# Third expert-weight buffer in the staging area: layout by gate and up matrix, first load of each layer split in two, counter expressions tidied

A Trainium2 kernel in raw Bass, reviewed for correctness before it was run.

## The reference

~~~python
import jax, jax.numpy as jnp
from jax import lax
import numpy as np
D_MODEL = 1024
BATCH = 1
SEQ = 256
DEPTH = 2
MEM_LEN = 256
HEAD_DIM = 64
POOL_WINDOWS = (2, 4, 8, 16)
POOL_WIDTH = D_MODEL // 4
POOL_GROUP = POOL_WIDTH // len(POOL_WINDOWS)
DSA_HEADS = 8
DSA_WIDTH = DSA_HEADS * HEAD_DIM
DSA_PATTERNS = ((128, 1), (512, 4), (2048, 16))
DSA_BLOCK = 128
MEM_HEADS = 4
MEM_WIDTH = MEM_HEADS * HEAD_DIM
MIX_WIDTH = POOL_WIDTH + DSA_WIDTH + MEM_WIDTH
IN_WIDTH = POOL_WIDTH + 3 * DSA_WIDTH + MEM_WIDTH
SPLITS = (POOL_WIDTH, POOL_WIDTH + DSA_WIDTH, POOL_WIDTH + 2 * DSA_WIDTH, POOL_WIDTH + 3 * DSA_WIDTH)
ROPE_THETA = 500000.0
ROT_DIM = HEAD_DIM // 4
N_EXPERTS = 64
TOP_K = 8
N_GROUPS = 8
TOPK_GROUPS = 4
D_EXPERT = 256
D_SHARED = 256
ROUTED_SCALE = 2.5
MOE_BLOCK = 128
LN_EPS = 1e-5
DEEPNORM_ALPHA = (2 * DEPTH) ** 0.25
DEEPNORM_BETA = (8 * DEPTH) ** -0.25
kernel_name = "hybrid_pool_dilated_mem_moe_deepnorm"
F32 = jnp.float32
def layer_norm(x, g, b):
    xf = x.astype(F32)
    mu = xf.mean(-1, keepdims=True)
    var = jnp.square(xf - mu).mean(-1, keepdims=True)
    return ((xf - mu) * lax.rsqrt(var + LN_EPS) * g.astype(F32) + b.astype(F32)).astype(x.dtype)
def rope_tables(S):
    pos = jnp.arange(S, dtype=F32)
    inv = ROPE_THETA ** (-jnp.arange(0, ROT_DIM, 2, dtype=F32) / ROT_DIM)
    ang = pos[:, None] * inv[None, :]
    return jnp.cos(ang), jnp.sin(ang)
def partial_rotary(x, cos, sin):
    half = ROT_DIM // 2
    xr = x[..., :ROT_DIM].astype(F32)
    x1, x2 = xr[..., :half], xr[..., half:]
    c, s = cos[None, :, None, :], sin[None, :, None, :]
    rot = jnp.concatenate([x1 * c - x2 * s, x2 * c + x1 * s], axis=-1).astype(x.dtype)
    return jnp.concatenate([rot, x[..., ROT_DIM:]], axis=-1)
def multiscale_pool(u, w_pool, pool_scale):
    B, S, _ = u.shape
    grp = u.astype(F32).reshape(B, S, len(POOL_WINDOWS), POOL_GROUP)
    csum = jnp.cumsum(grp, axis=1)
    t = jnp.arange(S)
    outs = []
    for g, w in enumerate(POOL_WINDOWS):
        cg = csum[:, :, g]
        lag = jnp.pad(cg, ((0, 0), (w, 0), (0, 0)))[:, :S]
        cnt = jnp.minimum(t + 1, w).astype(F32)[None, :, None]
        outs.append((cg - lag) / cnt - grp[:, :, g])
    pooled = jnp.stack(outs, axis=2).astype(u.dtype)
    mixed = jnp.einsum('bsgc,gcd->bsgd', pooled, w_pool)
    return mixed.reshape(B, S, POOL_WIDTH) * pool_scale
def dilated_window_branch(q, k, v, dilation, lookback):
    B, S, H, Dh = q.shape
    L = S // dilation
    nb = -(-L // DSA_BLOCK)
    Lp = nb * DSA_BLOCK
    def split(a):
        a = a.reshape(B, L, dilation, H, Dh)
        return jnp.pad(a, ((0, 0), (0, Lp - L), (0, 0), (0, 0), (0, 0)))
    def band(a):
        a = jnp.pad(split(a), ((0, 0), (DSA_BLOCK, 0), (0, 0), (0, 0), (0, 0)))
        a = a.reshape(B, nb + 1, DSA_BLOCK, dilation, H, Dh)
        return jnp.concatenate([a[:, :-1], a[:, 1:]], axis=2)
    qs = split(q).reshape(B, nb, DSA_BLOCK, dilation, H, Dh).astype(F32)
    kb, vb = band(k).astype(F32), band(v).astype(F32)
    s = jnp.einsum('bnqrhd,bnkrhd->bnrhqk', qs, kb) * (Dh ** -0.5)
    qi = jnp.arange(DSA_BLOCK)[:, None]
    kj = jnp.arange(2 * DSA_BLOCK)[None, :]
    diff = qi + DSA_BLOCK - kj
    key_row = (jnp.arange(nb)[:, None, None] - 1) * DSA_BLOCK + kj[None]
    valid = ((diff >= 0) & (diff <= lookback))[None] & (key_row >= 0)
    s = jnp.where(valid[None, :, None, None], s, -jnp.inf)
    m = s.max(-1, keepdims=True)
    p = jnp.exp(s - m)
    den = p.sum(-1, keepdims=True)
    o = jnp.einsum('bnrhqk,bnkrhd->bnqrhd', p / den, vb)
    lse = (m + jnp.log(den))[..., 0]
    o = o.reshape(B, Lp, dilation, H, Dh)[:, :L].reshape(B, S, H, Dh)
    lse = lse.transpose(0, 1, 4, 2, 3).reshape(B, Lp, dilation, H)[:, :L].reshape(B, S, H)
    return o, lse
def dilated_attention(q, k, v):
    outs, lses = [], []
    for window, dilation in DSA_PATTERNS:
        o, lse = dilated_window_branch(q, k, v, dilation, window // dilation)
        outs.append(o)
        lses.append(lse)
    wts = jax.nn.softmax(jnp.stack(lses, axis=0), axis=0)
    return jnp.einsum('pbsh,pbshd->bshd', wts, jnp.stack(outs, axis=0))
def memory_attention(q, k, v):
    s = jnp.einsum('bshd,bmhd->bhsm', q.astype(F32), k.astype(F32)) * (HEAD_DIM ** -0.5)
    p = jax.nn.softmax(s, axis=-1)
    return jnp.einsum('bhsm,bmhd->bshd', p, v.astype(F32))
def hybrid_mixer(x, mem, w_in, w_pool, pool_scale, w_mem_kv, w_out, cos, sin):
    B, S, _ = x.shape
    h = x @ w_in
    u, q, k, v, qm = jnp.split(h, list(SPLITS), axis=-1)
    heads = lambda a: a.reshape(a.shape[0], a.shape[1], -1, HEAD_DIM)
    q = partial_rotary(heads(q), cos, sin)
    k = partial_rotary(heads(k), cos, sin)
    y_pool = multiscale_pool(u, w_pool, pool_scale)
    y_dsa = dilated_attention(q, k, heads(v)).astype(x.dtype).reshape(B, S, DSA_WIDTH)
    km, vm = jnp.split(mem @ w_mem_kv, 2, axis=-1)
    y_mem = memory_attention(heads(qm), heads(km), heads(vm)).astype(x.dtype).reshape(B, S, MEM_WIDTH)
    return jnp.concatenate([y_pool, y_dsa, y_mem], axis=-1) @ w_out
def swiglu(x, wg, wu, wd):
    return (jax.nn.silu(x @ wg) * (x @ wu)) @ wd
def route(xf, w_router, router_bias):
    N = xf.shape[0]
    scores = jax.nn.sigmoid((xf @ w_router).astype(F32))
    biased = scores + router_bias.astype(F32)
    grp_score = lax.top_k(biased.reshape(N, N_GROUPS, -1), 2)[0].sum(-1)
    _, grp_idx = lax.top_k(grp_score, TOPK_GROUPS)
    grp_mask = jax.nn.one_hot(grp_idx, N_GROUPS, dtype=F32).sum(-2) > 0
    expert_mask = jnp.repeat(grp_mask, N_EXPERTS // N_GROUPS, axis=-1)
    _, top_idx = lax.top_k(jnp.where(expert_mask, biased, -jnp.inf), TOP_K)
    top_w = jnp.take_along_axis(scores, top_idx, axis=-1)
    top_w = top_w / top_w.sum(-1, keepdims=True) * ROUTED_SCALE
    return top_idx, top_w
def routed_experts(xf, top_idx, top_w, w_gate, w_up, w_down):
    N, D = xf.shape
    A = N * TOP_K
    e_flat = top_idx.reshape(A)
    tok_flat = jnp.repeat(jnp.arange(N, dtype=jnp.int32), TOP_K)
    order = jnp.argsort(e_flat)
    e_sorted, tok_sorted = e_flat[order], tok_flat[order]
    w_sorted = top_w.reshape(A)[order]
    counts = jnp.bincount(e_flat, length=N_EXPERTS)
    padded = (counts + MOE_BLOCK - 1) // MOE_BLOCK * MOE_BLOCK
    pend = jnp.cumsum(padded)
    pstart = pend - padded
    start = jnp.cumsum(counts) - counts
    dest = pstart[e_sorted] + jnp.arange(A) - start[e_sorted]
    n_blocks = -(-A // MOE_BLOCK) + N_EXPERTS
    rows_tok = jnp.zeros((n_blocks * MOE_BLOCK,), jnp.int32).at[dest].set(tok_sorted)
    block_e = jnp.minimum(jnp.searchsorted(pend, jnp.arange(n_blocks) * MOE_BLOCK, side='right'), N_EXPERTS - 1)
    xb = xf[rows_tok].reshape(n_blocks, MOE_BLOCK, D)
    def expert_block(args):
        xblk, e = args
        return swiglu(xblk, w_gate[e], w_up[e], w_down[e])
    yb = lax.map(expert_block, (xb, block_e)).reshape(n_blocks * MOE_BLOCK, D)
    contrib = yb[dest] * w_sorted[:, None].astype(yb.dtype)
    return jax.ops.segment_sum(contrib, tok_sorted, num_segments=N)
def moe_ffn(x, w_router, router_bias, w_gate, w_up, w_down, ws_gate, ws_up, ws_down):
    B, S, D = x.shape
    xf = x.reshape(B * S, D)
    top_idx, top_w = route(xf, w_router, router_bias)
    y = routed_experts(xf, top_idx, top_w, w_gate, w_up, w_down) + swiglu(xf, ws_gate, ws_up, ws_down)
    return y.reshape(B, S, D)
def setup_inputs(seed: int = 0) -> dict:
    key = jax.random.key(seed)
    ks = jax.random.split(key, 20)
    nrm = lambda k, shape, scale: jax.random.normal(k, shape, F32) * scale
    L, D, E = DEPTH, D_MODEL, N_EXPERTS
    return {
        "x": nrm(ks[0], (BATCH, SEQ, D), 1.0),
        "mem": nrm(ks[1], (BATCH, MEM_LEN, D), 1.0),
        "w_in": nrm(ks[2], (L, D, IN_WIDTH), D ** -0.5),
        "w_pool": nrm(ks[3], (L, len(POOL_WINDOWS), POOL_GROUP, POOL_GROUP), POOL_GROUP ** -0.5),
        "pool_scale": 1.0 + nrm(ks[4], (L, POOL_WIDTH), 0.1),
        "w_mem_kv": nrm(ks[5], (L, D, 2 * MEM_WIDTH), D ** -0.5),
        "w_out": nrm(ks[6], (L, MIX_WIDTH, D), MIX_WIDTH ** -0.5 * DEEPNORM_BETA),
        "ln1_g": 1.0 + nrm(ks[7], (L, D), 0.02),
        "ln1_b": nrm(ks[8], (L, D), 0.02),
        "w_router": nrm(ks[9], (L, D, E), D ** -0.5),
        "router_bias": nrm(ks[10], (L, E), 0.01),
        "w_gate": nrm(ks[11], (L, E, D, D_EXPERT), D ** -0.5),
        "w_up": nrm(ks[12], (L, E, D, D_EXPERT), D ** -0.5),
        "w_down": nrm(ks[13], (L, E, D_EXPERT, D), D_EXPERT ** -0.5 * DEEPNORM_BETA),
        "ws_gate": nrm(ks[14], (L, D, D_SHARED), D ** -0.5),
        "ws_up": nrm(ks[15], (L, D, D_SHARED), D ** -0.5),
        "ws_down": nrm(ks[16], (L, D_SHARED, D), D_SHARED ** -0.5 * DEEPNORM_BETA),
        "ln2_g": 1.0 + nrm(ks[17], (L, D), 0.02),
        "ln2_b": nrm(ks[18], (L, D), 0.02),
    }
def reference(x, mem, w_in, w_pool, pool_scale, w_mem_kv, w_out, ln1_g, ln1_b, w_router, router_bias,
              w_gate, w_up, w_down, ws_gate, ws_up, ws_down, ln2_g, ln2_b):
    cos, sin = rope_tables(x.shape[1])
    for l in range(DEPTH):
        mix = hybrid_mixer(x, mem, w_in[l], w_pool[l], pool_scale[l], w_mem_kv[l], w_out[l], cos, sin)
        x = layer_norm(DEEPNORM_ALPHA * x + mix, ln1_g[l], ln1_b[l])
        ffn = moe_ffn(x, w_router[l], router_bias[l], w_gate[l], w_up[l], w_down[l],
                      ws_gate[l], ws_up[l], ws_down[l])
        x = layer_norm(DEEPNORM_ALPHA * x + ffn, ln2_g[l], ln2_b[l])
    return x
_drawn_inputs = setup_inputs
def setup_inputs(seed=0):
    import zlib
    import numpy as np
    out = dict(_drawn_inputs(seed))
    spreads = {}
    factors = {}
    for name, (base, spread) in spreads.items():
        noise = np.random.default_rng([zlib.crc32(name.encode()), seed]).standard_normal(out[name].shape)
        drawn = base * np.exp(spread * noise) if base else spread * noise
        out[name] = __import__('jax').numpy.asarray(drawn.astype(out[name].dtype))
    for name, factor in factors.items():
        out[name] = (out[name] * factor).astype(out[name].dtype)
    return out
~~~

## The kernel before

This version passed the check below.

Parts that the change does not touch are left out, as marked.

~~~python
from contextlib import ExitStack
import numpy as np
import concourse.bass as bass
from concourse import mybir
F32 = mybir.dt.float32
BF16 = mybir.dt.bfloat16
I32 = mybir.dt.int32
ALU = mybir.AluOpType
ACT = mybir.ActivationFunctionType
AX = mybir.AxisListType
P = 128
DEPTH, D, S = 2, 1024, 256
NT = S // P
KD = D // P
HD = 64
DSA_HEADS, MEM_HEADS = 8, 4
SCALE = HD ** -0.5
WINDOWS = (2, 4, 8, 16)
PATTERNS = ((128, 1), (512, 4), (2048, 16))
ROT = HD // 4
POOL_W = D // 4
E, TOPK, GROUPS, TOP_GROUPS = 64, 8, 8, 4
F = 256
KF = F // P
SLOTS = 64
PAIRS = E // 2
PAIR_STEP = 6
PEELED = PAIRS % PAIR_STEP
USES = [len(range(g, PAIRS, 3)) for g in range(3)]
ROUNDS = S // SLOTS
ROUTED_SCALE = 2.5
ALPHA = float((2 * DEPTH) ** 0.25)
EPS = 1e-5
BIG = 1e30
GONE = -3e38
CONSTS = {}
# ... lines 37 to 41 left out
NCONST = _at
def constants():
# ... lines 44 to 71 left out
        d = qi - kj
        m += (d >= 0) & (d % dil == 0) & (d // dil <= window // dil)
    m = np.concatenate([m[:P, :P], m[P:]], axis=1)
    put("mult", m)
    put("bias", np.where(m > 0, 0.0, -BIG))
    s = np.arange(S)
    pool = np.zeros((S, len(WINDOWS), S), np.float32)
    for n, w in enumerate(WINDOWS):
        inside = (qi <= s[None]) & (qi > s[None] - w)
        pool[:, n] = inside / np.minimum(s + 1, w)[None] - (qi == s[None])
    pool = pool.reshape(NT, P, -1).transpose(1, 0, 2).reshape(P, -1)
    return c, np.ascontiguousarray(pool.astype(np.float32))
UNITS = DSA_HEADS + MEM_HEADS
FILLS = ([(f"memT{g}", 4 + g) for g in range(4)] + [("kmT", 4), ("vm", 5)]
         + [(f"xTa{g}", g) for g in range(4)]
         + [(f"{a}{i}", (2 if a == "raw" else 6) + i % 2) for i in range(4) for a in ("raw", "rot")]
         + [("v0", 0), ("v1", 1)])
for _u in range(UNITS):
    FILLS += [(f"s{_u}", 4 + _u % 2)]
    FILLS += {0: [("u", 2)], 2: [("qm", 3)], 4: [("pooled", 2)], 5: [("pmix", 3)],
              6: [("wo0", 2)], 7: [("wo1", 3)]}.get(_u, [])
    FILLS += [(f"pT{_u}", 6 + _u % 2)]
    if _u % 2:
        FILLS += [(f"o{_u // 2}", (_u // 2) % 2)]
FILLS += [("wo2", 4), ("xTb0", 6), ("xTb1", 7), ("wo3", 5), ("logit0", 2), ("sh0", 4), ("xTb2", 0), ("xTb3", 1)]
FILLS += [("logit1", 3), ("sh1", 5), ("cum", 2), ("shT", 6)]
FILLS += [(f"acc{i}", i) for i in range(4)]
PER_BANK = [sum(b == n for _, b in FILLS) for n in range(8)]
BANK_OF = dict(FILLS)
ORDER = {name: sum(b == bank for _, b in FILLS[:i]) for i, (name, bank) in enumerate(FILLS)}
CHUNKS = ["mem", "kv", "q", "k", "v", "uqm", "wo0", "wo1", "sgu", "sd"]
LAST_USE = ["memT3", "vm", "raw1", "raw3", "v1", "qm", "wo2", "wo3", "sh1", "acc3"]
NCH = len(CHUNKS)
DVE_LINKS = 77
def build(nc, x, mem, w_in, w_pool, pool_scale, w_mem_kv, w_out, ln1_g, ln1_b, w_router,
          router_bias, w_gate, w_up, w_down, ws_gate, ws_up, ws_down, ln2_g, ln2_b,
          consts, pool_mat, out):
    with ExitStack() as ctx:
        def sb(name, shape, dt=F32):
            return ctx.enter_context(nc.sbuf_tensor(name, shape, dt))
        def sem(name):
            return ctx.enter_context(nc.semaphore(name))
        bank = [ctx.enter_context(nc.psum_tensor(f"bank{i}", [P, 512], F32)) for i in range(8)]
        acc = bank[0:4]
        G, H, Y = bank[4], bank[5], bank[6:8]
        gu = sb("gu", [P, 2, 2, 2, KD, F])
        dn = sb("dn", [P, 2, 2, KF, D])
        stage = sb("stage", [P, 2, KD * 512])
        xs = sb("xs", [P, NT, D])
        xT = sb("xT", [P, KD, S])
        cst = sb("cst", [P, NCONST])
        r8 = sb("r8", [P, 2048])
        small = sb("small", [P, 64])
        identb = sb("identb", [P, P], BF16)
        beforeb = sb("beforeb", [P, P], BF16)
        onesb = sb("onesb", [P, P], BF16)
        wr = sb("wr", [P, KD, E])
        rb = sb("rb", [P, E])
        wp = sb("wp", [P, 2, HD])
        psc = sb("psc", [P, 2])
        epst = sb("epst", [P, 1])
        scratch = sb("scratch", [P, 10752])
        off = [0]
        def part(n, dt=F32):
            v = scratch[:, off[0]:off[0] + n]
            off[0] += n
            assert off[0] <= 10752, off[0]
            return v if dt == F32 else v.bitcast(dt)
        qkT = part(8 * S).rearrange("p (c s) -> p c s", s=S)
        vv = part(NT * 512).rearrange("p (t n) -> p t n", t=NT)
# ... lines 142 to 150 left out
        memT = mixT
        off[0] = 0
        xsp = part(NT * 3 * D // 2, BF16).rearrange("p (t s d) -> p t s d", t=NT, s=3)
        xres = part(NT * D).rearrange("p (t d) -> p t d", t=NT)
        ysp = part(3 * D // 2, BF16).rearrange("p (s d) -> p s d", s=3)
        xg = part(KD * P).rearrange("p (k c) -> p k c", k=KD)
        hh = part(2 * F).rearrange("p (t n) -> p t n", t=NT)
        hT = part(2 * F)
        sg = part(2 * F).rearrange("p (t n) -> p t n", t=NT)
        sel = part(NT * P // 2, BF16).rearrange("p (t c) -> p t c", t=NT)
        selT = part(2 * S // 2, BF16).rearrange("p (b s) -> p b s", b=2)
        pos = part(NT * E)
        w3 = part(NT * E * 3 // 2, BF16).rearrange("p (t e s) -> p t e s", t=NT, s=3)
        off[0] = NT * 3 * D // 2 + NT * D
        sig = part(NT * E)
        biased = part(NT * E)
        masked = part(NT * E)
        chosen = part(NT * E)
        wts = part(NT * E)
        wres = part(NT * E)
        chosenb = part(NT * E // 2, BF16)
        g8 = part(NT * GROUPS * 8)
        gs = part(NT * GROUPS)
        cmp1 = part(GROUPS * GROUPS)
        cmp2 = part(GROUPS * GROUPS)
        rank = part(NT * GROUPS)
        gneg = part(NT * GROUPS)
        top = part(NT * 8)
        assert off[0] <= NT * 3 * D // 2 + NT * D + 3 * D // 2
        counts_i = sb("counts_i", [P, 1], I32)
        yres = xres[:, 0, :]
        GU = [gu[:, 0], gu[:, 1],
              stage[:].rearrange("p h (g k n) -> p h g k n", g=2, k=KD)]
        def cc(name):
            return cst[:, CONSTS[name][0]:CONSTS[name][1]]
        ident = cc("ident")
        mem_sb = stage[:, 0, 0:2 * D].rearrange("p (t d) -> p t d", t=2)
        pool_sb = r8[:].rearrange("p (t g s) -> p t g s", t=NT, g=len(WINDOWS))
        prob = raw
        lng, lnb = r8[:, 0:D], r8[:, D:2 * D]
        mx = [small[:, 0:2], small[:, 2:4]]
        negm = [small[:, 4:6], small[:, 6:8]]
        den = [small[:, 8:10], small[:, 10:12]]
        rden = [small[:, 12:14], small[:, 14:16]]
        mv = small[:, 16:20].rearrange("p (t n) -> p t n", t=NT)
        std = small[:, 20:22]
        rstd = small[:, 22:24]
        stats = small[:, 24:48].rearrange("p (t h n) -> p t h n", t=NT, h=2)
        wsum = small[:, 48:50]
        wrec = small[:, 50:52]
        wslot = small[:, 52:54]
        cntf = small[:, 54:55]
        full = [sem(f"bank{i}_full") for i in range(8)]
        read = [sem(f"bank{i}_read") for i in range(8)]
        const_in = sem("const_in")
        carried = sem("carried")
        x_in = sem("x_in")
        setup_done = sem("setup_done")
        small_in = sem("small_in")
        pool_in = sem("pool_in")
        ln_in = sem("ln_in")
        chunk_in = [sem(f"chunk_in{i}") for i in range(2)]
        x_ready = sem("x_ready")
        qk_sb = sem("qk_sb")
        negm_rd = sem("negm_rd")
# ... lines 216 to 228 left out
        class Pass:
            def __init__(self, tag, per_layer):
                self.per_layer = per_layer
                self.sel_rd = sem(f"{tag}_sel_rd")
                self.g_full = sem(f"{tag}_g_full")
                self.g_sb = sem(f"{tag}_g_sb")
                self.selT_ps = sem(f"{tag}_selT_ps")
                self.selT_sb = sem(f"{tag}_selT_sb")
# ... lines 237 to 255 left out
        block = ctx.enter_context(nc.Block())
        def stand_alone(eng):
            eng.sem_inc(carried, 1)
        def x_at(l, i, t):
            return x_ready, 4 * l + 2 * i + t + 2
        def x_before(l):
            return x_ready, 4 * l + 1
        def full_at(l, name):
            b = BANK_OF[name]
            return full[b], l * PER_BANK[b] + ORDER[name] + 1
# ... lines 266 to 268 left out
        def free_at(l, name):
            b = BANK_OF[name]
            return read[b], l * PER_BANK[b] + ORDER[name] + 1
        def pairs_of_pass(eng, base, body, start=0):
            for q in range(start, PEELED):
                body(base + q, q, q % 3, q % 2, q // 3, q == 0, False)
            with eng.Fori(0, (PAIRS - PEELED) // PAIR_STEP - 1) as i:
                for j in range(PEELED, PEELED + PAIR_STEP):
                    body(base + PAIR_STEP * i + j, PAIR_STEP * i + j, j % 3, j % 2, PAIR_STEP // 3 * i + j // 3,
                         False, False)
            for q in range(PAIRS - PAIR_STEP, PAIRS):
                body(base + q, q, q % 3, q % 2, q // 3, False, q == PAIRS - 1)
        def passes(eng, l, run, skipped):
            run(main, l, None)
            eng.wait_ge(route_rd, l + 1)
            stand_alone(eng)
            cnt = eng.value_load(counts_i[0:1, 0:1], min_val=0, max_val=S)
            with eng.If(cnt > SLOTS):
                eng.wait_ge(main.comb, l * PAIRS + PAIRS)
                stand_alone(eng)
                with eng.Fori(0, ROUNDS - 1) as r:
                    run(more, l * (ROUNDS - 1) + r, l * (ROUNDS - 1) + r)
# ... lines 291 to 295 left out
        def _(sp):
# ... lines 297 to 305 left out
            dv = w_down.rearrange("l (r e) (p k) n -> (l r) p e (k n)", e=2, k=KF)
            def chunk(l, c):
                half = c % 2
                if c >= 2:
                    sp.wait_ge(*full_at(l, LAST_USE[c - 2]))
                dst = stage[:, half, :].rearrange("p (k n) -> p k n", k=KD)
                name = CHUNKS[c]
                stand_alone(sp)
                s_in = chunk_in[half]
                if name == "sgu":
                    sp.dma_start(dst[:, :, 0:256], sgv[l]).then_inc(s_in, 16)
                    sp.dma_start(dst[:, :, 256:512], suv[l]).then_inc(s_in, 16)
                elif name == "mem":
                    for t in range(2):
                        sp.dma_start(mem_sb[:, t, :], mem[0, t * P:(t + 1) * P, :]).then_inc(s_in, 16)
                elif name == "uqm":
                    for j, at in ((0, 0), (1, POOL_W + 3 * 512)):
                        sp.dma_start(dst[:, :, j * 256:(j + 1) * 256], win[l][:, :, at:at + 256]).then_inc(s_in, 16)
                else:
                    if name == "kv":
                        src = kvv[l]
                    elif name in ("q", "k", "v"):
                        at = POOL_W + 512 * "qkv".index(name)
                        src = win[l][:, :, at:at + 512]
                    elif name in ("wo0", "wo1"):
                        at = 512 * int(name[2])
                        src = wov[l][:, :, at:at + 512]
                    else:
                        src, dst = sdv[l], stage[:, half, 0:KF * D].rearrange("p (k n) -> p k n", k=KF)
                    cut = src.shape[1] // 2
                    sp.dma_start(dst[:, 0:cut], src[:, 0:cut]).then_inc(s_in, 16)
                    sp.dma_start(dst[:, cut:], src[:, cut:]).then_inc(s_in, 16)
            def load_gu(ps, l, q, g, n_free):
                if n_free is not None:
                    sp.wait_ge(ps.h_full, n_free)
                for j, src in ((0, gv), (1, uv)):
                    sp.dma_start(GU[g][:, :, j, :, :].rearrange("p e k n -> p e (k n)"), src[l * PAIRS + q])\
                        .then_inc(ps.w_in[0][g], 16)
            def load_dn(ps, l, q, b, n_free):
                if n_free is not None:
                    sp.wait_ge(ps.y_full, 2 * n_free)
                sp.dma_start(dn[:, b].rearrange("p e k n -> p e (k n)"), dv[l * PAIRS + q]).then_inc(ps.w_in[1][b], 16)
            with sp.Fori(0, DEPTH) as l:
                chunk(l, 0)
                chunk(l, 1)
                sp.wait_ge(*x_before(l))
                chunk(l, 2)
                chunk(l, 3)
                sp.dma_start(wr[:], w_router.rearrange("l (p k) e -> l p k e", k=KD)[l]).then_inc(small_in, 16)
                sp.dma_start(rb[:], router_bias.rearrange("l (o e) -> l o e", o=1)[l].to_broadcast([P, E])).then_inc(small_in, 16)
                for g2 in range(2):
                    sp.dma_start(wp[64 * g2:64 * g2 + 64], w_pool.rearrange("l (j h) c d -> l h c j d", h=2)[l, g2]).then_inc(small_in, 16)
                sp.dma_start(psc[:], pool_scale.rearrange("l (j p) -> l p j", p=P)[l], allow_slow_non_contiguous=True).then_inc(small_in, 16)
                sp.dma_start(r8[:], pool_mat).then_inc(pool_in, 16)
                for c in range(4, 6):
                    chunk(l, c)
                load_gu(main, l, 0, 0, None)
                load_dn(main, l, 0, 0, None)
                chunk(l, 6)
                chunk(l, 7)
                load_gu(main, l, 1, 1, None)
                load_dn(main, l, 1, 1, None)
                sp.wait_ge(*full_at(l, "pooled"))
                sp.dma_start(lng, ln1_g.rearrange("l (o d) -> l o d", o=1)[l].to_broadcast([P, D])).then_inc(ln_in, 16)
                sp.dma_start(lnb, ln1_b.rearrange("l (o d) -> l o d", o=1)[l].to_broadcast([P, D])).then_inc(ln_in, 16)
                chunk(l, 8)
                chunk(l, 9)
                sp.wait_ge(*x_at(l, 0, NT - 1))
                sp.dma_start(lng, ln2_g.rearrange("l (o d) -> l o d", o=1)[l].to_broadcast([P, D])).then_inc(ln_in, 16)
                sp.dma_start(lnb, ln2_b.rearrange("l (o d) -> l o d", o=1)[l].to_broadcast([P, D])).then_inc(ln_in, 16)
                def run(ps, turn, round_):
                    base = turn * PAIRS
                    if round_ is not None:
                        for q in range(2):
                            load_gu(ps, l, q, q, None)
                            load_dn(ps, l, q, q, None)
                    else:
                        sp.wait_ge(*full_at(l, "acc3"))
                        stand_alone(sp)
                    load_gu(ps, l, 2, 2, None)
                    def body(n, q, g, b, use, first, last):
                        if not last:
                            load_gu(ps, l, q + 1, (g + 1) % 3, n - 1)
                        load_dn(ps, l, q, b, n - 1)
                    pairs_of_pass(sp, base, body, start=PEELED)
                    if round_ is not None:
                        sp.wait_ge(ps.comb, base + PAIRS)
                        stand_alone(sp)
                def skipped(n):
                    for g in range(3):
                        sp.sem_inc(mgu_in[g], n // PAIRS * USES[g] * 32)
                    for b in range(2):
                        sp.sem_inc(mdn_in[b], n * 8)
                passes(sp, l, run, skipped)
            for t in range(NT):
                sp.wait_ge(*x_at(DEPTH - 1, 1, t))
                sp.dma_start(out[0, t * P:(t + 1) * P, :], xs[:, t, :]).then_inc(out_done, 16)
            sp.wait_ge(out_done, 16 * NT)
        @block.tensor
        def _(pe):
            pe.wait_ge(const_in, 16)
            pe.wait_ge(setup_done, 1)
            layer = [None]
            def fill(l, name):
                pe.wait_ge(*free_at(l, name))
                return bank[BANK_OF[name]]
            def filled(l, name, ins):
                ins.then_inc(full[BANK_OF[name]], 1)
            def chunk_wait(l, c):
                pe.wait_ge(chunk_in[c % 2], l * (32 * NCH // 2) + 32 * (c // 2 + 1))
            def transposes(l, tag, src, tile_ready):
                for t in range(NT):
                    for w in tile_ready(t):
                        pe.wait_ge(*w)
                    for g in range(4):
                        o = fill(l, f"{tag}{g}") if t == 0 else bank[BANK_OF[f"{tag}{g}"]]
                        for kk in range(2):
                            m = pe.transpose(o[:, kk * S + t * P:kk * S + t * P + P], src[:, t, 2 * g + kk::KD], ident)
                        if t == NT - 1:
                            filled(l, f"{tag}{g}", m)
            def gather(ps, n, half, g_free):
                for w in g_free:
                    pe.wait_ge(*w)
                for kk in range(4):
                    k = 4 * half + kk
                    for j in range(3 * NT):
                        t, s = j // 3, j % 3
                        m = pe.matmul(G[:, kk * P:(kk + 1) * P], xsp[:, t, s, k::KD], sel[:, t, :],
                                      start=j == 0, stop=j == 3 * NT - 1)
                m.then_inc(ps.g_full, 1)
            def turn_sel(ps, n, q):
                pe.wait_ge(ps.g_sb, 2 * n + 2)
                gb = G[:].bitcast(BF16)
                for t in range(NT):
                    pe.transpose(gb[:, t * P:(t + 1) * P], sel[:, t, :], identb[:])
                for t in range(NT):
                    wq = w3[:, t].rearrange("p (r e) s -> p r (e s)", e=2)
                    m = pe.matmul(G[:, 256:262], sel[:, t, :], wq[:, q, :],
                                  start=t == 0, stop=t == NT - 1)
                m.then_inc(ps.selT_ps, 1)
            def combine(ps, n, b):
                pe.wait_ge(ps.lo_rd, 2 * n + 2)
                for t in range(NT):
                    for half in range(2):
                        for s in range(3):
                            m = pe.matmul(acc[2 * t + half][:, :], selT[:, b, t * P:(t + 1) * P],
                                          ysp[:, s, half * 512:(half + 1) * 512],
                                          start=False, stop=False, skip_group_check=True)
                m.then_inc(ps.comb, 1)
            def shared_turn(l):
                o = fill(l, "shT")
                for t in range(NT):
                    pe.wait_ge(*read_at(l, f"sh{t}"))
                    for kc in range(KF):
                        m = pe.transpose(o[:, (2 * t + kc) * P:(2 * t + kc + 1) * P], hh[:, t, kc::KF], ident)
                filled(l, "shT", m)
            def shared_down(l):
                pe.wait_ge(*read_at(l, "shT"))
                chunk_wait(l, 9)
                wd = stage[:, 1, 0:KF * D].rearrange("p (k n) -> p k n", k=KF)
                for t in range(NT):
                    for half in range(2):
                        name = f"acc{2 * t + half}"
                        o = fill(l, name)
                        for kc in range(KF):
                            m = pe.matmul(o[:, :], hT[:, (2 * t + kc) * P:(2 * t + kc + 1) * P],
                                          wd[:, kc, half * 512:(half + 1) * 512],
                                          start=kc == 0, stop=kc == KF - 1, skip_group_check=True)
                        filled(l, name, m)
            def run(ps, turn, round_):
                base = turn * PAIRS
                n0 = base
                if round_ is None:
                    pe.wait_ge(*read_at(layer[0], "sh0"))
                pe.wait_ge(ps.sel_rd, n0 + 1)
                gather(ps, n0, 0, [])
                if round_ is None:
                    shared_turn(layer[0])
                gather(ps, n0, 1, [(ps.g_sb, 2 * n0 + 1)])
                if round_ is None:
                    shared_down(layer[0])
                turn_sel(ps, n0, 0)
                def body(n, q, g, b, use, first, last):
                    pe.wait_ge(ps.g_sb, 2 * n + 2)
                    pe.wait_ge(ps.w_in[0][g], (turn * USES[g] + use) * 32 + 32)
                    if not first:
                        pe.wait_ge(ps.hT_sb, n)
                    for k in range(KD):
                        for a in range(2):
                            m = pe.matmul(H[64 * a:64 * a + 64, :], xg[:, k, 64 * a:64 * a + 64],
                                          GU[g][:, a, :, k, :], start=k == 0, stop=k == KD - 1)
                    m.then_inc(ps.h_full, 1)
                    if not last:
                        pe.wait_ge(ps.sel_rd, n + 2)
                        gather(ps, n + 1, 0, [(ps.selT_sb, n + 1)])
                    if not first:
                        combine(ps, n - 1, 1 - b)
                    pe.wait_ge(ps.h_rd, n + 1)
                    for kc in range(KF):
                        m = pe.transpose(H[:, kc * P:(kc + 1) * P], hh[:, 0, kc::KF], ident)
                    m.then_inc(ps.hT_ps, 1)
                    if not last:
                        gather(ps, n + 1, 1, [(ps.g_sb, 2 * n + 3)])
                    pe.wait_ge(ps.w_in[1][b], (n - b) * 8 + 16)
                    pe.wait_ge(ps.hT_sb, n + 1)
                    for half in range(2):
                        if not first:
                            pe.wait_ge(ps.res_rd, 2 * n - 1 + half)
                        for kc in range(KF):
                            for a in range(2):
                                m = pe.matmul(Y[half][64 * a:64 * a + 64, :],
                                              hT[:, kc * P + 64 * a:kc * P + 64 * a + 64],
                                              dn[:, b, a, kc, half * 512:(half + 1) * 512],
                                              start=kc == 0, stop=kc == KF - 1)
                        m.then_inc(ps.y_full, 1)
                    if not last:
                        turn_sel(ps, n + 1, q + 1)
                pairs_of_pass(pe, base, body)
                combine(ps, base + PAIRS - 1, 1)
            def skipped(n):
                for s_, k in ((more.g_full, 2), (more.selT_ps, 1), (more.h_full, 1), (more.hT_ps, 1),
                              (more.y_full, 2), (more.comb, 1)):
                    pe.sem_inc(s_, n * k)
            with pe.Fori(0, DEPTH) as l:
# ... lines 530 to 537 left out
                W = [stage[:, h, :].rearrange("p (k n) -> p k n", k=KD) for h in range(2)]
# ... lines 539 to 550 left out
                pe.wait_ge(x_in, 16)
                transposes(l, "xTa", xs, lambda t: [x_before(l)] if t == 0 else [])
                for g in range(4):
                    pe.wait_ge(*read_at(l, f"xTa{g}"))
# ... lines 555 to 608 left out
                def pool_channels():
                    pe.wait_ge(*read_at(l, "pooled"))
                    pe.wait_ge(small_in, 80 * l + 80)
                    o = fill(l, "pmix")
                    stand_alone(pe)
                    for g in range(4):
                        h0 = 64 * (g % 2)
# ... lines 616 to 618 left out
                def project(i, ks):
# ... lines 620 to 624 left out
                    for k in ks:
                        pe.wait_ge(*read_at(l, "pmix" if k < 2 else f"o{k - 2}"))
                        m = pe.matmul(o[:, :], mixT[:, k, t * P:(t + 1) * P], W[half][:, k, :],
                                      start=k == 0, stop=k == KD - 1, skip_group_check=True)
# ... lines 629 to 638 left out
                def scores(u):
# ... lines 640 to 643 left out
                    if u < DSA_HEADS:
                        q, k = qkT[h0:h0 + 64, c, :], qkT[h0:h0 + 64, 4 + c, :]
                        pe.matmul(o[:, 0:P], q[:, 0:P], k[:, 0:P], start=True, stop=True)
                        m = pe.matmul(o[:, P:3 * P], q[:, P:S], k, start=True, stop=True)
                    else:
                        c -= 4
                        for t in range(NT):
# ... lines 651 to 653 left out
                def turn_probs(u):
                    o = fill(l, f"pT{u}")
                    pe.wait_ge(p_rd, UNITS * l + u + 1)
                    src = (0, 1, 2) if u < DSA_HEADS else (0, 2, 1, 3)
                    for j, s_ in enumerate(src):
                        m = pe.transpose(o[:, j * P:(j + 1) * P], prob[:, u % 2, s_ * P:(s_ + 1) * P], ident)
                    filled(l, f"pT{u}", m)
                def outputs(u):
# ... lines 662 to 667 left out
                    if u < DSA_HEADS:
                        pe.matmul(o[h0:h0 + 64, 0:S], vv[:, 0, 64 * u:64 * u + 64], pt[:, 0:S], start=True, stop=False)
                        m = pe.matmul(o[h0:h0 + 64, P:S], vv[:, 1, 64 * u:64 * u + 64], pt[:, S:S + P], start=False, stop=True)
                    else:
                        h = u - DSA_HEADS
                        for t in range(2):
# ... lines 674 to 737 left out
        def _(act):
            act.wait_ge(chunk_in[0], 32)
            act.dma_start(xs[:], x[0].rearrange("(t p) d -> p t d", p=P)).then_inc(x_in, 16)
            act.wait_ge(setup_done, 1)
            def copy(out_, in_, **kw):
                return act.activation(out_, in_, ACT.Copy, **kw)
            def take(l, name):
                act.wait_ge(*full_at(l, name))
                return bank[BANK_OF[name]]
            def evac(l, name, dst):
                copy(dst, take(l, name)[:, :]).then_inc(read[BANK_OF[name]], 1)
            def run(ps, turn, round_):
                base = turn * PAIRS
                def g_half(n, half):
                    act.wait_ge(ps.g_full, 2 * n + half + 1)
                    copy(xg[:, 4 * half:4 * half + 4, :].rearrange("p k c -> p (k c)"), G[:, :]).then_inc(ps.g_sb, 1)
                g_half(base, 0)
                g_half(base, 1)
                def body(n, q, g, b, use, first, last):
                    act.wait_ge(ps.h_full, n + 1)
                    act.activation(sg[:, 0, :], H[:, 0:F], ACT.Silu).then_inc(ps.silu_rd, 1)
                    if not last:
                        g_half(n + 1, 0)
                        g_half(n + 1, 1)
# ... lines 762 to 766 left out
                    for half in range(2):
                        act.wait_ge(ps.res_rd, 2 * n + half + 1)
                        copy(ysp[:, 1, half * 512:(half + 1) * 512], yres[:, half * 512:(half + 1) * 512])\
                            .then_inc(ps.mid_rd, 1)
                pairs_of_pass(act, base, body)
            def skipped(n):
                for s_, k in ((more.g_sb, 2), (more.silu_rd, 1), (more.hi_rd, 2), (more.mid_rd, 2)):
                    act.sem_inc(s_, n * k)
            with act.Fori(0, DEPTH) as l:
# ... lines 776 to 787 left out
                def exps(u):
                    act.wait_ge(negm_rd, UNITS * l + u + 1)
                    if u < DSA_HEADS:
# ... lines 791 to 793 left out
                        m.then_inc(exp_rd, 1)
                    else:
                        if u >= 2:
                            act.wait_ge(*full_at(l, f"pT{u - 2}"))
                        s_ = take(l, f"s{u}")
                        for t in range(NT):
# ... lines 800 to 803 left out
                def turned(u):
                    w = 3 * P if u < DSA_HEADS else 4 * P
                    if u >= 2:
                        act.wait_ge(*full_at(l, f"o{(u - 2) // 2}"))
                    s_ = take(l, f"pT{u}")
                    copy(pT[:, u % 2, 0:w], s_[:, 0:w]).then_inc(read[BANK_OF[f"pT{u}"]], 1)
# ... lines 810 to 827 left out
                def split(t, part):
                    if part == 0:
                        act.wait_ge(*x_at(l, 0, t))
                        copy(xsp[:, t, 0, :], xs[:, t, :]).then_inc(split_hi, 1)
                    else:
                        act.wait_ge(split_rs, 2 * l + t + 1)
                        copy(xsp[:, t, 1, :], xres[:, t, :]).then_inc(split_hi, 1)
# ... lines 835 to 853 left out
                for t in range(NT):
                    act.wait_ge(*full_at(l, f"sh{t}"))
                    act.activation(sg[:, t, :], bank[BANK_OF[f"sh{t}"]][:, 0:F], ACT.Silu).then_inc(ssilu, 1)
                passes(act, l, run, skipped)
# ... lines 858 to 860 left out
        def _(dve):
# ... lines 862 to 875 left out
            def take(l, name):
                dve.wait_ge(*full_at(l, name))
                return bank[BANK_OF[name]]
            def evac(l, name, dst):
                dve.tensor_copy(dst, take(l, name)[:, :]).then_inc(read[BANK_OF[name]], 1)
            def residual_stats(l, i, t, names):
# ... lines 882 to 888 left out
                link(m)
                stand_alone(dve)
                dve.bn_aggr(mv[:, t, :], stats[:, t, :, :]).then_inc(var_rd, 1)
            def normalised(l, i, t):
# ... lines 893 to 901 left out
            def split_last(l, t):
                dve.wait_ge(split_hi, 4 * l + 2 + t + 1)
                dve.tensor_tensor(xsp[:, t, 2, :], xres[:, t, :], xsp[:, t, 1, :], ALU.subtract).then_inc(split_rd, 1)
            def run(ps, turn, round_):
                base = turn * PAIRS
                if round_ is not None:
                    dve.tensor_scalar(pos, pos, -float(SLOTS), None, ALU.add).then_inc(pos_rd, 1)
                    dve.wait_ge(pos_rd, round_ + 1)
                slots = cc("slot").unsqueeze(1).to_broadcast([P, 2, SLOTS])
                posv = pos.rearrange("p (t r e) -> p t r e", t=NT, e=2)
                def build_sel(n, q, wait):
                    if wait:
                        dve.wait_ge(ps.selT_ps, n)
                    for t in range(NT):
                        m = dve.tensor_tensor(sel[:, t, :].rearrange("p (e c) -> p e c", e=2), slots,
                                              posv[:, t, q, :].unsqueeze(2).to_broadcast([P, 2, SLOTS]), ALU.is_equal)
                    m.then_inc(ps.sel_rd, 1)
                def take_selT(n, b):
                    dve.wait_ge(ps.selT_ps, n + 1)
# ... lines 921 to 924 left out
                    m.then_inc(ps.selT_sb, 1)
                build_sel(base, 0, False)
                if round_ is None:
                    l = layer[0]
                    for t in range(NT):
# ... lines 930 to 933 left out
                    evac(l, "shT", hT)
                take_selT(base, 0)
                def body(n, q, g, b, use, first, last):
                    if not last:
                        build_sel(n + 1, q + 1, True)
                    dve.wait_ge(ps.silu_rd, n + 1)
# ... lines 940 to 942 left out
                    dve.wait_ge(ps.selT_sb, n + 1)
                    if not first:
                        dve.wait_ge(ps.lo_rd, 2 * n)
                    for half in range(2):
                        dve.wait_ge(ps.hi_rd, 2 * n + half + 1)
                        dve.scalar_tensor_tensor(yres[:, half * 512:(half + 1) * 512], Y[half][:, :], wslot[:, b:b + 1],
                                                 ysp[:, 0, half * 512:(half + 1) * 512], ALU.mult, ALU.subtract)\
                            .then_inc(ps.res_rd, 1)
                    if not last:
                        take_selT(n + 1, 1 - b)
                    for half in range(2):
                        dve.wait_ge(ps.mid_rd, 2 * n + half + 1)
                        dve.tensor_tensor(ysp[:, 2, half * 512:(half + 1) * 512], yres[:, half * 512:(half + 1) * 512],
                                          ysp[:, 1, half * 512:(half + 1) * 512], ALU.subtract).then_inc(ps.lo_rd, 1)
                pairs_of_pass(dve, base, body)
                dve.wait_ge(ps.comb, base + PAIRS)
            def skipped(n):
                for s_, k in ((more.sel_rd, 1), (more.selT_sb, 1), (more.h_rd, 1), (more.hT_sb, 1),
                              (more.res_rd, 2), (more.lo_rd, 2)):
                    dve.sem_inc(s_, n * k)
                dve.sem_inc(pos_rd, n // PAIRS)
            with dve.Fori(0, DEPTH) as l:
# ... lines 965 to 988 left out
                def maxima(u):
                    i = u % 2
                    o = take(l, f"s{u}")
                    if u < DSA_HEADS:
                        if u >= 2:
                            dve.wait_ge(*full_at(l, f"pT{u - 2}"))
                        stand_alone(dve)
                        for t, a, z in ((0, 0, P), (1, P, 3 * P)):
                            m = dve.tensor_tensor_reduce(prob[:, i, a:z], o[:, a:z], cc("bias")[:, a:z], 1.0, -3e38,
                                                         ALU.add, ALU.max, mx[i][:, t:t + 1])
                        m.then_inc(read[BANK_OF[f"s{u}"]], 1)
                        dve.wait_ge(*read_at(l, f"s{u}"))
                    else:
                        link(dve.tensor_reduce(mx[i], o[:, :].rearrange("p (t s) -> p t s", t=NT), AX.X, ALU.max))
                    dve.tensor_scalar(negm[i], mx[i], -SCALE, None, ALU.mult).then_inc(negm_rd, 1)
                def normalise(u):
                    i = u % 2
                    if u < DSA_HEADS:
                        dve.wait_ge(exp_rd, DSA_HEADS * l + u + 1)
                    else:
                        dve.wait_ge(*read_at(l, f"s{u}"))
                    cuts = ((0, 0, P), (1, P, 3 * P)) if u < DSA_HEADS else ((0, 0, S), (1, S, 2 * S))
                    if u < DSA_HEADS:
                        for t, a, z in cuts:
# ... lines 1013 to 1033 left out
                def route(t):
# ... lines 1035 to 1041 left out
                    link(dve.tensor_tensor(biased_, sig_, rb[:], ALU.add))
                    stand_alone(dve)
                    for j in range(GROUPS):
                        m = dve.max(g8_[:, 8 * j:8 * j + 8], biased_[:, 8 * j:8 * j + 8])
# ... lines 1046 to 1062 left out
                    link(dve.tensor_tensor(m3, m3, gneg_.unsqueeze(2).to_broadcast([P, GROUPS, 8]), ALU.add))
                    stand_alone(dve)
                    link(dve.max(tile(top, 8), masked_))
                    stand_alone(dve)
                    link(dve.match_replace(chosen_, tile(top, 8), masked_, GONE))
                    link(dve.tensor_scalar(chosen_, chosen_, GONE / 2, None, ALU.is_lt))
# ... lines 1069 to 1095 left out
_INS = ["x", "mem", "w_in", "w_pool", "pool_scale", "w_mem_kv", "w_out", "ln1_g", "ln1_b", "w_router",
        "router_bias", "w_gate", "w_up", "w_down", "ws_gate", "ws_up", "ws_down", "ln2_g", "ln2_b"]
def kernel(**inputs):
# ... lines 1099 to 1105 left out
    for name, a in given.items():
        arrays[f"in_{name}"] = a
        args.append(nc.dram_tensor(f"in_{name}", a.shape, mybir.dt.from_np(a.dtype), kind="ExternalInput").ap())
    args.append(nc.dram_tensor("out_x", (1, S, D), F32, kind="ExternalOutput").ap())
# ... lines 1110 to 1113 left out
~~~

## The change

The third gate/up buffer of the routed experts lies over the two halves of `stage`, which the layer's weight chunks use first. The change lays it out so that one half holds the gate matrices of both experts of a pair and the other half holds the up matrices. The gate load can then start as soon as the shared gate/up weights in half 0 have been read, while the up load still waits for the shared down projection to finish with half 1. The helper names `NCH` and `n0` are folded into the expressions that used them.

~~~diff
--- before.py
+++ after.py
@@ -100,9 +100,8 @@
 BANK_OF = dict(FILLS)
 ORDER = {name: sum(b == bank for _, b in FILLS[:i]) for i, (name, bank) in enumerate(FILLS)}
 CHUNKS = ["mem", "kv", "q", "k", "v", "uqm", "wo0", "wo1", "sgu", "sd"]
 LAST_USE = ["memT3", "vm", "raw1", "raw3", "v1", "qm", "wo2", "wo3", "sh1", "acc3"]
-NCH = len(CHUNKS)
 DVE_LINKS = 77
 def build(nc, x, mem, w_in, w_pool, pool_scale, w_mem_kv, w_out, ln1_g, ln1_b, w_router,
           router_bias, w_gate, w_up, w_down, ws_gate, ws_up, ws_down, ln2_g, ln2_b,
           consts, pool_mat, out):
@@ -179,9 +178,9 @@
         assert off[0] <= NT * 3 * D // 2 + NT * D + 3 * D // 2
         counts_i = sb("counts_i", [P, 1], I32)
         yres = xres[:, 0, :]
         GU = [gu[:, 0], gu[:, 1],
-              stage[:].rearrange("p h (g k n) -> p h g k n", g=2, k=KD)]
+              stage[:].rearrange("p g (e k n) -> p e g k n", e=2, k=KD)]
         def cc(name):
             return cst[:, CONSTS[name][0]:CONSTS[name][1]]
         ident = cc("ident")
         mem_sb = stage[:, 0, 0:2 * D].rearrange("p (t d) -> p t d", t=2)
@@ -334,12 +333,15 @@
                         src, dst = sdv[l], stage[:, half, 0:KF * D].rearrange("p (k n) -> p k n", k=KF)
                     cut = src.shape[1] // 2
                     sp.dma_start(dst[:, 0:cut], src[:, 0:cut]).then_inc(s_in, 16)
                     sp.dma_start(dst[:, cut:], src[:, cut:]).then_inc(s_in, 16)
-            def load_gu(ps, l, q, g, n_free):
+            def load_gu(ps, l, q, g, n_free, free=None):
                 if n_free is not None:
                     sp.wait_ge(ps.h_full, n_free)
                 for j, src in ((0, gv), (1, uv)):
+                    if free is not None:
+                        sp.wait_ge(*full_at(l, free[j]))
+                        stand_alone(sp)
                     sp.dma_start(GU[g][:, :, j, :, :].rearrange("p e k n -> p e (k n)"), src[l * PAIRS + q])\
                         .then_inc(ps.w_in[0][g], 16)
             def load_dn(ps, l, q, b, n_free):
                 if n_free is not None:
@@ -374,16 +376,15 @@
                 sp.dma_start(lng, ln2_g.rearrange("l (o d) -> l o d", o=1)[l].to_broadcast([P, D])).then_inc(ln_in, 16)
                 sp.dma_start(lnb, ln2_b.rearrange("l (o d) -> l o d", o=1)[l].to_broadcast([P, D])).then_inc(ln_in, 16)
                 def run(ps, turn, round_):
                     base = turn * PAIRS
-                    if round_ is not None:
+                    if round_ is None:
+                        load_gu(ps, l, 2, 2, None, free=("sh1", "acc3"))
+                    else:
                         for q in range(2):
                             load_gu(ps, l, q, q, None)
                             load_dn(ps, l, q, q, None)
-                    else:
-                        sp.wait_ge(*full_at(l, "acc3"))
-                        stand_alone(sp)
-                    load_gu(ps, l, 2, 2, None)
+                        load_gu(ps, l, 2, 2, None)
                     def body(n, q, g, b, use, first, last):
                         if not last:
                             load_gu(ps, l, q + 1, (g + 1) % 3, n - 1)
                         load_dn(ps, l, q, b, n - 1)
@@ -411,9 +412,9 @@
                 return bank[BANK_OF[name]]
             def filled(l, name, ins):
                 ins.then_inc(full[BANK_OF[name]], 1)
             def chunk_wait(l, c):
-                pe.wait_ge(chunk_in[c % 2], l * (32 * NCH // 2) + 32 * (c // 2 + 1))
+                pe.wait_ge(chunk_in[c % 2], l * 16 * len(CHUNKS) + 32 * (c // 2 + 1))
             def transposes(l, tag, src, tile_ready):
                 for t in range(NT):
                     for w in tile_ready(t):
                         pe.wait_ge(*w)
@@ -473,19 +474,18 @@
                                           start=kc == 0, stop=kc == KF - 1, skip_group_check=True)
                         filled(l, name, m)
             def run(ps, turn, round_):
                 base = turn * PAIRS
-                n0 = base
                 if round_ is None:
                     pe.wait_ge(*read_at(layer[0], "sh0"))
-                pe.wait_ge(ps.sel_rd, n0 + 1)
-                gather(ps, n0, 0, [])
+                pe.wait_ge(ps.sel_rd, base + 1)
+                gather(ps, base, 0, [])
                 if round_ is None:
                     shared_turn(layer[0])
-                gather(ps, n0, 1, [(ps.g_sb, 2 * n0 + 1)])
+                gather(ps, base, 1, [(ps.g_sb, 2 * base + 1)])
                 if round_ is None:
                     shared_down(layer[0])
-                turn_sel(ps, n0, 0)
+                turn_sel(ps, base, 0)
                 def body(n, q, g, b, use, first, last):
                     pe.wait_ge(ps.g_sb, 2 * n + 2)
                     pe.wait_ge(ps.w_in[0][g], (turn * USES[g] + use) * 32 + 32)
                     if not first:
~~~

## The check

The check is the build for the chip, then a run in the instruction-level simulator with its race detector on. The run must end, and the outputs must be finite and agree with the reference within bounds. The ways it can end:

A. it passes
B. a data race: two accesses to the same memory (SBUF, PSUM or DRAM) that nothing orders, a PSUM bank conflict among them
C. a semaphore race: a wait that different increments can meet, or an increment or clear that is not ordered with a wait and can change what the wait sees
D. deadlock or hang: instructions wait on each other for ever, whether the build finds the cycle, the simulator stops, or the run times out
E. NaN or inf turns up in an output or on the way
F. wrong values: finite, but they differ from the reference by more than the check allows
G. a read of memory that was never written or still holds another tile's data, or an access out of bounds
H. the build refuses the kernel: no space, an operand or instruction that the hardware rules do not allow, or a check of the builder such as low-precision accumulation
I. the chip stops the program with an error

## The review, before the run

**Layout of `GU[2]`.** `stage` is `[P, 2, 4096]`. The new view `"p g (e k n) -> p e g k n"` with e=2, k=8 gives n=256, so its shape `[P, 2, 2, 8, 256]` matches `gu[:, 0]`.
- Element (e, g, k, n) sits at 4096g + 2048e + 256k + n. This covers all 8192 words once.
- The DMA slice `GU[g][:, :, j, :, :]` is all of half j. Its `k` step of 256 lets `(k n)` merge, and `dn[:, b]` in `load_dn` already has the same form.
- The matmul operand `GU[g][:, a, :, k, :]` is two runs of 256, now 4096 apart instead of 2048. That is well inside the 16-bit step the Trainium skill gives for operands (SBUF page). The column order stays gate then up, so `H[:, 0:F]` is still the Silu input.
- Writer and reader use one view, so values cannot move between experts.

**First load, half 0 (the place that deserves the least trust).** The gate DMA now starts after `full_at(l, "sh1")` instead of after `acc3`.
- Even-numbered chunks use half 0: mem, q, v, wo0, sgu. The last occupant is sgu, and `LAST_USE[8]` is `"sh1"`.
- `chunk` never exercised that entry, because it reads only `LAST_USE[c - 2]` up to index 7. It therefore has to be right by itself.
- `FILLS` puts `sh0` before `sh1`, and no later fill needs sgu. `shared_turn` reads `hh`, and `shared_down` reads `stage[:, 1]`.
- PE completes matmuls in order, so `sh1` covers the reads for `sh0`. It also covers the sgu DMA, on whose arrival those matmuls depend.
- Bank 5 is filled by memT1, vm, s1, s3, s5, s7, s9, s11, wo3 and sh1. The wait is therefore for 10l + 10, the last fill of the layer, and only PE's `filled` raises that semaphore.

**First load, half 1.** Its last occupant is sd, read as `wd` through `acc3`. The up DMA waits for `full_at(l, "acc3")`, as the whole load did before. The gate DMA writes only half 0, so it does not touch `wd` while `shared_down` runs.

**Later loads of buffer 2.** Body n loads pair n+1 after `h_full >= n-1`, so pair n-2, the previous user, is done. The view changes nothing here.

**Next layer.** Buffer 2 is last used by pair 29. SP's last `load_dn`, at pair 31, waits for `y_full >= 2*(base+30)`, so pair 29 has finished its Y product and hence its H product. `chunk(l, 0)` and `chunk(l, 1)` of the next trip follow that in SP order.

**Arrival counts.** Each load still adds 16 twice to `w_in[0][2]`. PE waits for `(turn * USES[g] + use) * 32 + 32`, the full count of both DMAs, so an early gate arrival alone gives 16 of 32 and cannot pass it. `USES[2]` is 10, or 320 per layer, unchanged.

**Deadlock.** SP waits on `sh1` and then `acc3`, in the order PE produces them. `sh1` does not need pair 2's weights. The SP position after `x_at(l, 0, NT - 1)` is unchanged. `stand_alone` only adds one more `carried` increment per layer, and no visible wait uses that semaphore.

**Overflow rounds.** The `else` branch still loads pairs 0, 1 and 2 in the same order, after `main.comb`.

**Tidied names.** `l * 16 * len(CHUNKS)` is 160l, equal to `32 * NCH // 2` times l. Each half gets five chunks of 32 per layer, so 160 is right. Products chained on loop values already occur in the `w_in` wait. PE's `run` is shown in full and no `n0` remains. `NCH` has no other visible use; a use in an omitted line would stop the build, but PE's chunk waits all go through `chunk_wait`.

**PSUM, numerics, initialisation.** Banks, accumulation flags and dtypes are untouched. Both halves are fully written before pair 2 reads them.

Chances: A 93%, B 2%, C 1%, D 1%, E 0.3%, F 1%, G 0.4%, H 1.2%, I 0.1%.

Forecast: A

## The result

The version passed the check.

## Why

The version before the change passed the same check, so only what the change moved needs an explanation.

**Layout and waits belong together.** With `"p g (e k n) -> p e g k n"`, `GU[2][:, :, 0]` is the whole of `stage[:, 0]` and `GU[2][:, :, 1]` the whole of `stage[:, 1]`. Each DMA of the first load therefore has one half, and one earlier tenant, to wait for. Under the old view, `"p h (g k n)"`, each matrix took 2048 words of both halves. An early gate DMA would then have written into half 1 while sd was still needed there as `wd`. That mix of old view and new waits was not run.

**Half 0.** The last chunk there is sgu, index 8, read by the fills `sh0` and `sh1`. `load_gu(ps, l, 2, 2, None, free=("sh1", "acc3"))` makes SP wait for the later of them. By the Trainium skill's TensorE page, matmuls complete in program order, so the increment on `sh1` also covers the reads for `sh0`. Those matmuls needed the sgu data, so the chunk's DMA has landed too. The wait is for 10l + 10 on bank 5, whose last fill in a layer is `sh1`. With `"sh0"` in its place the gate load could overwrite sgu while the matmuls of `sh1` read it (not run).

**Half 1.** `shared_down` reads `wd = stage[:, 1, 0:KF * D]` up to `acc3`. The up DMA still waits for that fill, as the whole load did before.

**Arrival.** The two DMAs now start at different times but raise one semaphore, `ps.w_in[0][g]`. PE waits for `(turn * USES[g] + use) * 32 + 32`, which needs both. A wait for half of that could have let PE read up weights that had not arrived (not run).

**No cycle.** In SP's order the wait on `sh1` stands before the wait on `acc3`. PE fills them in that order, and neither needs pair 2's weights. SP already blocked on `acc3` at this place, so it waits for no later event than before.

**Reuse.** Pair n+1 goes into the buffer of pair n-2 after `h_full` has reached n-1, which counts pairs 0 to n-2. Before the next layer's chunks, the last `load_dn` waits for `y_full` at 2*(base + 30), which is past pair 29, the last user of buffer 2.

**Chunk counts.** `l * 16 * len(CHUNKS)` is 160l, as before: five chunks of 32 per half and layer. A factor of 32 would have asked for 352 on `chunk_in[0]` at the first chunk of layer 1, more than the 320 that the whole run adds, and PE would have hung (not run).

**What the evidence does not settle.** The pass does not show whether the earlier gate load saves time, nor whether the overflow rounds ran, since that depends on `cnt > SLOTS` for the data used. Their load order is unchanged, but they use the new view as well.

## On a chip

A simulator pass says nothing about the time gained by the earlier gate load, and no timing is shown. The Trainium skill's DMA page says that with two DMAs in flight on one semaphore, a partial count does not tell which has landed; the code waits only for the full 32 of the pair, so that hazard is closed by the code, though no run on a chip is shown.

## The review in hindsight

The forecast was right. The step that decided it was to treat `LAST_USE[8]` as unproven: `chunk` reads that list only up to index 7, so in the code shown the entry `"sh1"` had never been exercised as a release. The review then worked out from `FILLS` that `sh1` is the last reader of sgu and the tenth and last fill of bank 5.

The second deciding step was the offset 4096g + 2048e + 256k + n, which shows that each DMA stays in one half, so that the early gate load cannot touch `wd`.

One gap is real but small: the review named no slip that the new layout guards against, so it does not say outright that the early wait would be unsafe with the old view. Its facts cover the case all the same.

## What to carry to other kernels

When a load into a shared buffer is split so that one part may start earlier, write out the address range of each part and check that it lies wholly in the region whose last reader the new wait names. Check that the named event is the last reader of that region, not just a late one, and work out its count from the fill list. Where the parts raise one semaphore, the consumer has to wait for the sum of all of them. When a constant in a wait is rewritten, compare its value per loop trip with the increments of one trip.
